# A change to a kernel

A Trainium2 kernel in Tile. Each change is traced through the code before it is run; then its result is given, and at the end why.

## The inputs

From the reference program:

~~~python
D_MODEL = 2048
BATCH = 1
SEQ = 512
DEPTH = 1
NSA_HEADS = 8
NSA_KV_GROUPS = 2
NSA_HG = NSA_HEADS // NSA_KV_GROUPS
NSA_DK = 128
NSA_WIDTH = NSA_HEADS * NSA_DK
KV_W = NSA_KV_GROUPS * NSA_DK
CMP_BLOCK = 32
CMP_STRIDE = 16
SEL_BLOCK = 64
SEL_TOPN = 16
WINDOW = 512
Q_BLOCK = 128
FORCE = 1e4
NEG = -1e30
RET_HEADS = 4
RET_DK = 256
RET_DV = 256
RET_WIDTH = RET_HEADS * RET_DV
RET_CHUNK = 128
ROPE_BASE = 10000.0
GN_EPS = 1e-6
MIX_WIDTH = NSA_WIDTH + RET_WIDTH
T5_BUCKETS = 32
T5_MAX_DIST = 128
D_FF = 4 * D_MODEL
NORM_EPS = 1e-6
IN_SIZES = [NSA_WIDTH, 6 * KV_W, 3 * NSA_HEADS, RET_HEADS * RET_DK, RET_HEADS * RET_DK, RET_WIDTH, RET_WIDTH]
D_IN = sum(IN_SIZES)
IN_OFFSETS = np.cumsum(IN_SIZES)[:-1].tolist()
kernel_name = "hymba_nsa_retention_sandwich_block"
_drawn_inputs = setup_inputs
def setup_inputs(seed: int = 0) -> dict:
    key = jax.random.key(seed)
    ks = jax.random.split(key, 20)
    f32 = jnp.float32
    def nrm(k, shape, scale):
        return jax.random.normal(k, shape, f32) * scale
    def gain(k):
        return 1.0 + nrm(k, (DEPTH, D_MODEL), 0.05)
    LDK = CMP_BLOCK * NSA_DK
    return {
        "x": nrm(ks[0], (BATCH, SEQ, D_MODEL), 1.0),
        "norm_mix_pre": gain(ks[1]),
        "w_in": nrm(ks[2], (DEPTH, D_MODEL, D_IN), D_MODEL ** -0.5),
        "cmp_pe_k": nrm(ks[3], (DEPTH, CMP_BLOCK, NSA_DK), 0.1),
        "cmp_w1_k": nrm(ks[4], (DEPTH, LDK, NSA_DK), LDK ** -0.5),
        "cmp_b1_k": nrm(ks[5], (DEPTH, NSA_DK), 0.02),
        "cmp_w2_k": nrm(ks[6], (DEPTH, NSA_DK, NSA_DK), NSA_DK ** -0.5),
        "cmp_pe_v": nrm(ks[7], (DEPTH, CMP_BLOCK, NSA_DK), 0.1),
        "cmp_w1_v": nrm(ks[8], (DEPTH, LDK, NSA_DK), LDK ** -0.5),
        "cmp_b1_v": nrm(ks[9], (DEPTH, NSA_DK), 0.02),
        "cmp_w2_v": nrm(ks[10], (DEPTH, NSA_DK, NSA_DK), NSA_DK ** -0.5),
        "t5_bias": nrm(ks[11], (T5_BUCKETS, NSA_HEADS), 0.2),
        "w_out": nrm(ks[12], (DEPTH, MIX_WIDTH, D_MODEL), MIX_WIDTH ** -0.5),
        "norm_mix_post": gain(ks[13]),
        "norm_mlp_pre": gain(ks[14]),
        "w_up": nrm(ks[15], (DEPTH, D_MODEL, D_FF), D_MODEL ** -0.5),
        "w_down": nrm(ks[16], (DEPTH, D_FF, D_MODEL), D_FF ** -0.5),
        "norm_mlp_post": gain(ks[17]),
    }
def setup_inputs(seed=0):
    import zlib
    import numpy as np
    out = dict(_drawn_inputs(seed))
    spreads = {}
    factors = {'cmp_pe_k': 8.0, 'cmp_b1_k': 56.422, 'cmp_b1_v': 7.102}
    for name, (base, spread) in spreads.items():
        noise = np.random.default_rng([zlib.crc32(name.encode()), seed]).standard_normal(out[name].shape)
        drawn = base * np.exp(spread * noise) if base else spread * noise
        out[name] = __import__('jax').numpy.asarray(drawn.astype(out[name].dtype))
    for name, factor in factors.items():
        out[name] = (out[name] * factor).astype(out[name].dtype)
    return out
~~~

## The kernel

This version passes the check below. Parts that the changes do not touch are left out, as marked.

~~~python
from collections import deque
from contextlib import ExitStack
import numpy as np
import concourse.bass as bass
import concourse.tile as tile
from concourse import mybir
from concourse._compat import with_exitstack
F32 = mybir.dt.float32
F32R = mybir.dt.float32r
AF = mybir.ActivationFunctionType
ALU = mybir.AluOpType
AX = mybir.AxisListType.X
P = 128
S = 512
NT = S // P
DM = 2048
KT = DM // P
DFF = 4 * DM
HA, NG, DK = 8, 2, 128
HR, DR = 4, 256
NCMP, STRIDE, CBLK = 31, 16, 32
NEG = -1e30
EPS = 1e-6
KC = 2
NSLAB = KT // KC
RD = 640
LAST = 384
OFF_KV = HA * DK
OFF_GATE = OFF_KV + 6 * NG * DK
OFF_QR = OFF_GATE + 3 * HA
# ... lines 31 to 33 left out
def shape_constants():
# ... lines 35 to 45 left out
    hot = np.zeros((33, 640), f)
    for m in range(640):
        d = S - 1 - m
        hot[bucket[d] if d >= 0 else 32, m] = 1.0
    misc = np.zeros((P, P + 1), f)
    misc[:, :P] = np.eye(P, dtype=f)
    misc[:, P] = np.arange(P) >= CBLK - 1
    return {"c_rot": rot, "c_dec": dec, "c_hot": hot, "c_misc": misc}
class Side:
    def __init__(self):
        self.units, self.a, self.b = [], 0, 0
        self.ga = self.gb = None
    def add(self, a, b, ready=lambda: True, ready_b=lambda: True):
        self.units.append((a, b, ready, ready_b))
    def first(self):
        while self.a < len(self.units) and self.a <= self.b + 1:
            if self.ga is None:
                if not self.units[self.a][2]():
                    return False
                self.ga = self.units[self.a][0]()
            if next(self.ga, "end") != "end":
                return True
            self.ga, self.a = None, self.a + 1
        return False
    def second(self):
        while self.b < self.a:
            if self.gb is None:
                if not self.units[self.b][3]():
                    return False
                self.gb = self.units[self.b][1]()
            if next(self.gb, "end") != "end":
                return True
            self.gb, self.b = None, self.b + 1
        return False
    def step(self):
        b = self.second()
        return self.first() or b
    def drain(self, units=None, firsts=0):
        while self.b < (len(self.units) if units is None else units) or self.a < firsts:
# ... lines 85 to 87 left out
def block_kernel(ctx: ExitStack, tc: tile.TileContext, x, norm_mix_pre, w_in, cmp_pe_k, cmp_w1_k, cmp_b1_k,
                 cmp_w2_k, cmp_pe_v, cmp_w1_v, cmp_b1_v, cmp_w2_v, t5_bias, w_out, norm_mix_post, norm_mlp_pre,
                 w_up, w_down, norm_mlp_post, c_rot, c_dec, c_hot, c_misc, out):
# ... lines 91 to 95 left out
    keep = ctx.enter_context(tc.tile_pool(name="keep", bufs=1))
    wctx = ExitStack()
    wr = wctx.enter_context(tc.tile_pool(name="wr", bufs=3, side="right"))
    dram = ctx.enter_context(tc.tile_pool(name="dram", bufs=1, space=bass.MemoryType.DRAM))
    mmctx, pctx = ExitStack(), ExitStack()
    mm = mmctx.enter_context(tc.tile_pool(name="mm", bufs=4, space=PS))
    pp = pctx.enter_context(tc.tile_pool(name="pp", bufs=1, space=PS, side="right"))
    misc = keep.tile([P, P + 1 + NT], F32, name="misc")
    ident = misc[:, :P]
    rowok = misc[:, P:P + 1]
    mhalf = misc[:, P + 1:]
    Hh = keep.tile([P, KT, S], F32R, name="Hh")
    Hl = keep.tile([P, KT, S], F32R, name="Hl")
    g3T = keep.tile([P, KT], F32, name="g3T")
    keep.tile([P, 8], F32, name="gap_h")
    mixd = dram.tile([DM, S], F32, name="mixd")
    ud = dram.tile([7, DFF // 512, P, 512], F32, name="ud")
    def split(hi, lo, src):
        nc.scalar.copy(hi, src)
        nc.vector.tensor_sub(lo, src, hi.bitcast(F32))
    def rows_of(t):
        return slice(t * P, (t + 1) * P)
    def wide(g, c0, n):
        return bass.AP(tensor=g.tensor, offset=g.offset + c0, ap=[[0, P], [1, n]])
    def mm3(ps, ah, al, bh, bl, first, last, more=False):
        nc.tensor.matmul(ps, ah, bh, start=first, stop=False, skip_group_check=more)
        nc.tensor.matmul(ps, ah, bl, start=False, stop=False, skip_group_check=more)
        nc.tensor.matmul(ps, al, bh, start=False, stop=last, skip_group_check=more)
    def inv_root(dst, ss, tmp, n, scale):
        nc.vector.tensor_scalar(tmp, ss, scale, EPS, op0=ALU.mult, op1=ALU.add)
        nc.gpsimd.tensor_tensor(dst, tmp, mhalf[:, :n], op=ALU.pow)
    def bank(tag, bufs=1):
        return pp.tile([P, S], F32, name=tag, tag=tag, bufs=bufs)
    class Slab:
        def __init__(self, w, row, cols, pool, scale=None):
            self.w, self.row, self.cols, self.pool, self.scale = w, row, cols, pool, scale
        def fetch(self, raw=None):
            self.raw = wr.tile([P, KC, S], F32, name="raw") if raw is None else raw
            n = 0
            for c0, c in self.cols:
                nc.sync.dma_start(self.raw[:, :, n:n + c], self.w[self.row:self.row + KC * P, c0:c0 + c].rearrange(
                    "(k p) n -> p k n", p=P))
                n += c
        def load(self):
            if not hasattr(self, "raw"):
                self.fetch()
            raw, n = self.raw, sum(c for _, c in self.cols)
            pool, width = self.pool()
            if pool is wp:
                hi, lo = (pool.tile([P, SL + 64], F32R, name=name)[:, :SL].rearrange("p (k n) -> p k n", k=KC)
# ... lines 146 to 161 left out
    def feat_major(slabs, nf, done, pool=None, before=None):
        ps = []
        def step(s):
            def work():
                if before:
                    before(s)
                if s == 0:
                    ps.extend((pool or mm).tile([P, S], F32, name="mm") for _ in range(nf))
# ... lines 170 to 180 left out
    def tok_major(slabs, width, done, pool=None, A=None, before=None):
        ah, al = A or (Hh, Hl)
        ps = []
        def step(s):
            def work():
                if before:
                    before(s)
                if s == 0:
                    ps.extend((pool or mm).tile([P, S], F32, name="mm") for _ in range(NT))
                sb = slabs[s]
                for t in range(NT):
                    for kk in range(KC):
                        k = s * KC + kk
                        mm3(ps[t][:, :width], ah[:, k, rows_of(t)], al[:, k, rows_of(t)], sb.hi[:, kk, :],
                            sb.lo[:, kk, :], k == 0, k == len(slabs) * KC - 1)
                    if s == len(slabs) - 1:
                        done(t, ps[t])
                    yield
            return work
        return [([slabs[s]], step(s)) for s in range(len(slabs))]
# ... lines 201 to 216 left out
    SPLIT = (11, 21, 11, 12, 11, 22, 11)
    ORDER = (0, 2, 1, 4, 3, 5, 6)
    SL = 1024
    class Ring:
        def __init__(self, *views):
            self.views = list(views)
        def take(self):
            self.views.append(self.views.pop(0))
            return self.views[-1]
    def halved(r):
        return [r[:, :SL], r[:, SL:]]
    class Feed:
        def __init__(self, phases, halves, ahead, tight, pool, place):
            self.phases, self.free, self.ahead, self.lent = phases, halves, ahead, []
            self.tight, self.pool, self.place = tight, pool, place
            self.room = SL + (64 if pool is wp else 128)
# ... lines 233 to 241 left out
        def by_dma(self, i):
            g, prod, _ = self.phases[i]
            return prod == 3 or prod == 6 and g in self.tight
        def late_sum(self, i):
            g, prod, source = self.phases[i]
            to, by = ADD[prod]
            src = source(by)
            k = src.shape[1] // 2
            for h in range(2):
                nc.gpsimd.dma_start(self.R[g, to, h].rearrange("p (k n) -> p k n", k=k), src[:, h * k:(h + 1) * k],
                                    accum_op=ALU.add)
        def load(self, most=99):
            while most and self.loads and self.free and self.loads[0][-1] <= self.n // 2 + self.ahead:
                most -= 1
                g, q, h, source, _ = self.loads.pop(0)
                r = self.R[g, q, h] = self.free.pop(0)
                src = source(q)
                k = src.shape[1] // 2
                nc.sync.dma_start(r.rearrange("p (k n) -> p k n", k=k), src[:, h * k:(h + 1) * k])
        def low(self):
            if self.held is None:
                return
            hi, lo, src, i, s = self.held
            nc.vector.tensor_sub(lo, src, hi.bitcast(F32))
            self.ready[2 * i + s] = (hi, lo)
            self.held = None
            for q in (11, 12, 21, 22):
                if self.last.get((self.phases[i][0], q)) == i:
                    r = self.R.pop((self.phases[i][0], q, s))
                    if all(r is not o for o in self.lent):
                        self.free.append(r)
        def advance(self):
# ... lines 274 to 278 left out
            g, prod, _ = self.phases[i]
# ... lines 280 to 282 left out
            src = self.R[g, SPLIT[prod], s]
            o = self.place(g, prod, s)
            hi = self.pool.tile([P, self.room], F32R, name="whi")[:, o:o + SL]
            lo = self.pool.tile([P, self.room], F32R, name="wlo")[:, o:o + SL]
            nc.scalar.copy(hi, src)
            self.low()
            self.held = hi, lo, src, i, s
# ... lines 290 to 294 left out
        def slab(self):
# ... lines 296 to 300 left out
            return self.ready.pop(self.at - 1)
# ... lines 302 to 304 left out
        def add(self, slabs, work):
            self.todo.append((self.at + slabs, work))
# ... lines 307 to 312 left out
    side = Side()
    class Driver:
        def __init__(self):
            self.steps, self.at = [], 0
        def run(self, upto=None, ahead=2, pump=None):
            upto = len(self.steps) if upto is None else upto
            while self.at < upto:
                need, work = self.steps[self.at]
                for sb in need:
                    self.load(sb)
                self.ahead(ahead)
                self.at += 1
                for c, _ in enumerate(work()):
                    if pump:
                        pump(c)
# ... lines 328 to 330 left out
        def ahead(self, n):
            i = self.at + 1
            while n > 0 and i < len(self.steps):
                for sb in self.steps[i][0]:
# ... lines 335 to 338 left out
    drv = Driver()
    gw = wctx.enter_context(tc.tile_pool(name="gapw", bufs=1, side="right"))
    gat = gw.tile([P, NT * 3 * HA + 48], F32, name="gat")[:, :NT * 3 * HA].rearrange("p (t h) -> p t h", t=NT)
    wp = wctx.enter_context(tc.tile_pool(name="wp", bufs=3, side="right"))
    pool_a = lambda: (wp, S)
    actx, rctx, ictx, xctx = ExitStack(), ExitStack(), ExitStack(), ExitStack()
    xp = xctx.enter_context(tc.tile_pool(name="start", bufs=1))
    def x_load(t, q):
        if q == 0:
            xts[t] = xp.tile([P, DM], F32, name="xt", tag="P", bufs=2)
# ... lines 349 to 351 left out
    ones = xp.tile([1, P], F32, name="ones")
# ... lines 353 to 356 left out
    g1 = xp.tile([1, DM], F32, name="g1", tag="P", bufs=2)
# ... lines 358 to 361 left out
    gb = xp.tile([P, DM], F32, name="gb", tag="big")
    def gain(q):
        c = slice(q * 512, (q + 1) * 512)
        ps = mm.tile([P, S], F32, name="mm")
        nc.tensor.matmul(ps, ones, g1[:, c], start=True, stop=True)
        return lambda: nc.vector.tensor_copy(gb[:, c], ps)
    def transposed(h, q, t):
        pt = bank("PT", 2)
        pt4 = pt.rearrange("p (j n) -> p j n", j=4)
        for j in range(4):
            nc.tensor.transpose(pt4[:, j, :], h[:, j * P:(j + 1) * P], ident)
        split(Hh[:, 4 * q:4 * q + 4, rows_of(t)], Hl[:, 4 * q:4 * q + 4, rows_of(t)], pt4)
    def x_square(t, q):
        if q == 0:
            hx[t] = xp.tile([P, DM if t % 2 else NG * 32 + DM], F32, name="h", tag="qT" if t % 2 else "kT")
            sx[t] = xp.tile([P, 8], F32, name="st", bufs=2)
# ... lines 378 to 385 left out
    vd = dram.tile([2, P, NT, 2, NG * DK], F32R, name="vd")
    def v_done(b, vst):
        def done(t, ps):
            g = gat[:, t, :]
            if b == 0:
                nc.scalar.activation(g, ps[:, NG * DK:NG * DK + 3 * HA], AF.Exp, scale=-1.0)
            v = vst().rearrange("p (a n) -> p a n", a=2)
            split(v[:, 0, :], v[:, 1, :], ps[:, :NG * DK])
            nc.gpsimd.dma_start(vd[:, :, t, b, :].rearrange("a p n -> p a n"), v)
            if b == 0:
                nc.vector.tensor_scalar_add(g, g, 1.0)
                nc.vector.reciprocal(g, g)
                if t == 0:
                    gc = g.rearrange("p (h b) -> p h b", b=3)[:, :, 0]
                    nc.vector.tensor_scalar_mul(gc, gc, rowok)
        return done
    ectx = ExitStack()
    ep = ectx.enter_context(tc.tile_pool(name="early", bufs=NSLAB, reuse_waits="tile"))
# ... lines 404 to 409 stand in the diff
    for q in (2, 3):
        c = slice(q * 512, (q + 1) * 512)
        nc.sync.dma_start(gb[:, c], wide(norm_mix_pre, q * 512, 512))
    v0[2].fetch()
    x_load(1, 0)
    x_load(1, 1)
    for i in range(3, NSLAB):
        v0[i].fetch(wp.tile([P, SL + 64], F32, name="raw", tag="whi" if i % 2 else "wlo")[:, :SL].rearrange(
            "p (k n) -> p k n", k=KC))
        if i in (3, 4):
            x_load(1, i - 1)
    for q in range(4):
        x_square(0, q)
# ... lines 423 to 431 left out
    for n in range(4 * NT):
# ... lines 433 to 441 left out
            x_scaled(scaled // 4, scaled % 4)
            scaled += 1
        if n < 2:
            v0[2 * n + 2].load()
            v0[2 * n + 3].load()
        if q < 2 and t + 1 < NT:
            x_square(t + 1, 2 * q)
            x_square(t + 1, 2 * q + 1)
        if q == 2 and t + 2 < NT:
            for i in range(4):
                x_load(t + 2, i)
        if n == 3:
            v1[0].fetch()
# ... lines 455 to 460 stand in the diff
        next(products, None)
        if q == 0:
# ... lines 463 to 476 stand in the diff
            h, c0 = q // 10 - 1, INC[n][q % 10 - 1]
            return w_in[h * 1024:(h + 1) * 1024, c0:c0 + 256].rearrange("(k p) n -> p k n", p=P)
        return source
    iearly = [(0, 0), (1, 0), (0, 1), (1, 1), (2, 0), (0, 2), (2, 1)]
    iphases = [((n, p) if p < 2 else n, p, in_source(n)) for n, p in iearly]
    iphases += [(n, p, in_source(n)) for n in range(len(INC)) for p in ORDER if (n, p) not in iearly]
    def in_place(g, p, s):
        return 56 if isinstance(g, int) and p == 6 and s else 16
    ifeed = Feed(iphases, more, 3, [], wp, in_place)
    ilater = Later()
    IA = [tuple(H[:, 0:8, 0:256] for H in (Hh, Hl)), tuple(H[:, 8:16, 0:256] for H in (Hh, Hl)),
          (sv[0], sv[1]), (sv[2], sv[3]), (sv[4], sv[5]), (sv[6], sv[7]),
          tuple(H[:, 8:16, 256:512] for H in (Hh, Hl))]
    def in_sums():
        add, sub = nc.vector.tensor_add, nc.vector.tensor_sub
# ... lines 492 to 505 left out
        def both(p, make):
# ... lines 507 to 512 left out
            for c in range(2):
                nc.scalar.copy(his[c][0], vs[c])
# ... lines 515 to 517 left out
        vs = [ip.tile([P, SL], F32, name="db", bufs=2).rearrange("p (k n) -> p k n", k=4) for _ in range(2)]
# ... lines 519 to 523 left out
    def in_done(n, p, ps):
        z = istate.setdefault(n, {})
        ps = ps.rearrange("p (f n) -> p f n", f=2)
        def part(i, j):
            return z[j].rearrange("p (f n) -> p f n", f=2)[:, :, i * 256:(i + 1) * 256]
        def store(j):
            nc.scalar.dma_start(pd[n, j], z[j])
        if p == 0:
            z[0] = ip.tile([P, SL], F32, name="da", bufs=3)
            nc.scalar.copy(part(1, 0), ps)
        elif p == 1:
            nc.scalar.copy(part(0, 0), ps)
        elif p == 2:
            z[1] = ip.tile([P, SL], F32, name="db", bufs=2)
            nc.scalar.copy(part(0, 1), ps)
# ... lines 539 to 549 left out
    def groups():
        sets = []
        for i, (g, p, _) in enumerate(iphases):
            n = g if isinstance(g, int) else g[0]
            more = p in (1, 6)
            if more:
                ps = held_in.pop((n, p))
# ... lines 557 to 560 left out
            for s in range(2):
                hi, lo = ifeed.slab()
                if s == 0 and sets:
                    in_done(*sets.pop())
                ilater.step()
                hi, lo = (v.rearrange("p (k n) -> p k n", k=4) for v in (hi, lo))
                xh, xl = IA[p]
                for f in range(2):
                    for kk in range(4):
                        k = 4 * s + kk
                        o = ps[:, f * 256:(f + 1) * 256]
                        start, last = k == 0 and not f and not more, k == 7 and f == 1
                        mm3(o, hi[:, kk, rows_of(f)], lo[:, kk, rows_of(f)], xh[:, k, :], xl[:, k, :], start, last,
                            more)
                    yield
            sets.append((n, p, ps))
        yield
# ... lines 578 to 584 stand in the diff
    drv.run(3, pump=sums)
    ifeed.load(4)
    drv.run(len(drv.steps) - 2, pump=sums)
    raws = [wr.tile([P, KC, S], F32, name="raw").rearrange("p k n -> p (k n)") for _ in range(3)]
# ... lines 589 to 598 stand in the diff
                next_up[i].fetch()
            raws = []
        if ifeed.at == 2 * len(iphases) and not hasattr(next_up[0], "hi"):
            next_up[0].load()
    assert not raws
# ... lines 604 to 632 stand in the diff
    kT = ap.tile([P, NG * 32 + DM], F32, name="kT")
    kS = kT[:, :NG * (32 + S)].rearrange("p (g n) -> p g n", g=NG)
    kW = kT[:, NG * (32 + S):].rearrange("p (g n) -> p g n", g=NG)
    nc.vector.memset(kS[:, :, 31:32], 0.0)
    vch = ap.tile([NCMP, NG * DK], F32R, name="vch")
    vcl = ap.tile([NCMP, NG * DK], F32R, name="vcl")
    def kv_load():
# ... lines 640 to 661 stand in the diff
        yield
        hid = bank("oT")
# ... lines 664 to 673 stand in the diff
        nc.vector.tensor_add(b1s[:, 1:2], b1s[:, 0:1], pt[:, 64:65])
        z = ap.tile([P, S], F32, name="z", tag="pl", bufs=2)[:DK, :252].rearrange("p (a n) -> p a n", a=4)
        nc.vector.tensor_scalar_add(z[:, 0, :], pt[:, :63], b1s[:, 1:2])
        nc.vector.tensor_mul(z[:, 1, :], z[:, 0, :], z[:, 0, :])
        nc.vector.tensor_scalar(z[:, 1, :], z[:, 1, :], 0.044715, 1.0, op0=ALU.mult, op1=ALU.add)
        nc.vector.tensor_mul(z[:, 1, :], z[:, 1, :], z[:, 0, :])
        nc.scalar.activation(z[:, 2, :], z[:, 1, :], AF.Exp, scale=-2.0 * float(np.sqrt(2.0 / np.pi)))
        yield
        nc.vector.tensor_scalar_add(z[:, 2, :], z[:, 2, :], 1.0)
        nc.vector.reciprocal(z[:, 2, :], z[:, 2, :])
        nc.vector.tensor_mul(z[:, 3, :], z[:, 0, :], z[:, 2, :])
        yield
        o = bank("PT", 2)
        if i == 0:
            nc.tensor.matmul(o[:, :63], w2s, z[:, 3, :], start=True, stop=True)
            for g in range(NG):
                nc.vector.tensor_copy(kS[:, g, :NCMP], o[:, g * 32:g * 32 + NCMP])
        else:
            for g in range(NG):
                nc.tensor.matmul(o[:NCMP, g * DK:(g + 1) * DK], z[:, 3, g * 32:g * 32 + NCMP], w2s,
                                 start=True, stop=True)
            split(vch, vcl, o[:NCMP, :NG * DK])
        yield
    QT, BT = {}, {}
    Vh = ap.tile([P, NT, 2, NG * DK], F32R, name="Vh")
    Vl = ap.tile([P, NT, 2, NG * DK], F32R, name="Vl")
    def k_load():
        nc.gpsimd.dma_start(kS[:, :, 32:], pd[G_K, 0].rearrange("p (g n) -> p g n", g=NG))
        nc.gpsimd.dma_start(kW, pd[G_K, 1].rearrange("p (g n) -> p g n", g=NG))
# ... lines 703 to 712 stand in the diff
        for p in range(0, P, RB):
            nc.gpsimd.dma_start(BT[g][p:p + RB], bass.AP(
                tensor=rd.tensor, offset=rd.offset + g * 4 * RB * RD + P - 1 - p,
                ap=[[RD - 1, RB], [RB * RD, 4], [1, S]]))
    def nsa_unit(g, i, pr):
        L = (i + 1) * P
        nv = 7 + 8 * i
        qs = rows_of(i)
        gs = slice(g * DK, (g + 1) * DK)
        own = {}
        def scores():
            Pt = ap.tile([P, 4, S], F32, name="Pt", tag="P", bufs=2)
            Pc = ap.tile([P, 2, 32], F32, name="Pc", bufs=2)
            st = ap.tile([P, 18], F32, name="nst", bufs=2)
            own.update(Pt=Pt, Pc=Pc)
            negm, sums, sc = (st[:, 6 * a:6 * a + 6] for a in range(3))
            c0 = 415 - 128 * i
            def compressed(hh, src):
                nc.vector.scalar_tensor_tensor(Pc[:, hh, :nv], src, scale,
                                               BT[g][:, 2 * pr + hh, c0:c0 + 16 * (nv - 1) + 1:16],
                                               op0=ALU.mult, op1=ALU.add)
            def score(b, hh):
                h = 2 * pr + hh
                sps = bank("S")
                c = 32 if b == 0 and i < NT - 1 else 0
                k = kW[:, g, :L] if b else kS[:, g, 32 - c:32 + L]
                nc.tensor.matmul(sps[:, :c + L], QT[g][:, h, qs], k, start=True, stop=True)
# ... lines 740 to 743 left out
            if i == NT - 1:
                cps = bank("S")
                for hh in range(2):
                    nc.tensor.matmul(cps[:, hh * 32:hh * 32 + nv], QT[g][:, 2 * pr + hh, qs], kS[:, g, :nv],
                                     start=True, stop=True)
                for hh in range(2):
                    compressed(hh, cps[:, hh * 32:hh * 32 + nv])
                yield
            for b in range(2):
                for hh in range(2):
                    score(b, hh)
                    if b and hh == 0:
                        nc.vector.tensor_reduce(negm[:, 0:2], Pc[:, :, :nv], axis=AX, op=ALU.max, negate=True)
                        nc.vector.tensor_reduce(negm[:, 2:4], Pt[:, 0:2, :L], axis=AX, op=ALU.max, negate=True)
                    if b == 0 or hh == 0:
# ... lines 759 to 765 stand in the diff
                dst = Pc[:, e, :nv] if e < 2 else Pt[:, e - 2, :L]
                nc.scalar.activation(dst, dst, AF.Exp, bias=negm[:, e:e + 1], scale=1.0, accum_out=sums[:, e:e + 1])
            yield
            def scaled():
                nc.vector.reciprocal(sums, sums)
                h0 = 3 * (4 * g + 2 * pr)
                nc.vector.tensor_mul(sc.rearrange("p (b h) -> p b h", h=2), sums.rearrange("p (b h) -> p b h", h=2),
                                     gat[:, i, h0:h0 + 6].rearrange("p (h b) -> p b h", b=3))
                for e in (2, 3, 4, 5, 0, 1):
                    dst = Pc[:, e, :nv] if e < 2 else Pt[:, e - 2, :L]
                    nc.vector.tensor_scalar_mul(dst, dst, sc[:, e:e + 1])
            own["scaled"] = scaled
        def mix():
# ... lines 779 to 781 left out
            oT = bank("oT")
            held = {}
            for j in range(i + 4):
                if j >= 2:
                    ph, pl = held[j - 2]
                    if j - 2 <= i:
                        for b in range(2):
                            bs = slice(b * 256, (b + 1) * 256)
                            mm3(oT[:, :256], Vh[:, j - 2, b, gs], Vl[:, j - 2, b, gs], ph[:, bs], pl[:, bs],
                                j == 2 and b == 0, False)
                    else:
                        mm3(oT[:, :256], vch[:nv, gs], vcl[:nv, gs], ph[:nv, :256], pl[:nv, :256], False, True)
                if j <= i + 1:
                    pt = bank("PT", 2)
                    ph = ap.tile([P, 512], F32R, name="ph", bufs=2)
                    pl = ap.tile([P, 512], F32R, name="pl", bufs=2)
                    if j <= i:
                        for e in range(4):
                            nc.tensor.transpose(pt[:, e * P:(e + 1) * P], Pt[:, e, rows_of(j)], ident)
                        split(ph, pl, pt)
                    else:
                        for hh in range(2):
                            nc.tensor.transpose(pt[:nv, hh * P:(hh + 1) * P], Pc[:, hh, :nv], ident)
                        split(ph[:nv, :256], pl[:nv, :256], pt[:nv, :256])
                    held[j] = (ph, pl)
                yield
            os_ = ap.tile([P, 2, P], F32, name="os")
            nc.scalar.copy(os_, oT[:, :256].rearrange("p (h q) -> p h q", h=2))
            hr = (4 * g + 2 * pr) * DK
            nc.scalar.dma_start(mixd[hr:hr + 2 * DK, qs].rearrange("(h p) q -> p h q", p=P), os_)
        return scores, mix
    RT = {}
    def qk_done(h):
        def done(f, ps):
            if f == 0:
                RT["qk", h] = rp.tile([P, 4, S], F32, name="QK")
            nc.scalar.copy(RT["qk", h][:, f, :], ps)
        return done
    def vg_done(h):
        def done(t, ps):
# ... lines 822 to 824 left out
            nc.scalar.copy(RT["v", h][:, t, :], ps[:, :DR])
            nc.scalar.copy(RT["g", h][:, t, :], ps[:, DR:])
        return done
    AT0 = [0, 512, 896, 1152]
    def ret_unit(h):
        def scores():
# ... lines 831 to 848 left out
            for j in range(NT):
                n = S - j * P
                sps = bank("S")
# ... lines 852 to 856 left out
        def outs():
# ... lines 858 to 864 left out
            def place(i, n):
                pt = bank("PT", 2)
                for d in range(2):
                    nc.tensor.transpose(pt[:, rows_of(d)], n[:, rows_of(d)], ident)
                pt2 = pt[:, :256].rearrange("p (h q) -> p h q", h=2)
                if h == HR - 1:
                    split(Hh[:, KT - 2:, rows_of(i)], Hl[:, KT - 2:, rows_of(i)], pt2)
                    return
                os_ = rp.tile([P, 2, P], F32, name="ros")
                nc.scalar.copy(os_, pt2)
                r0 = HA * DK + h * DR
# ... lines 876 to 879 left out
            for i in range(NT):
                o = bank("oT")
# ... lines 882 to 893 left out
                yield
                if i + 1 < NT:
                    gate(i + 1)
                held = (i, n)
                yield
            yield
            place(*held)
            yield
        return scores, outs
    def proj(cols, done, tok=False):
        sl = next_up if cols[0][0] == OFF_QR else slabs_of(w_in, cols, pool_a)
        n = sum(c for _, c in cols)
        drv.steps += tok_major(sl, n, done) if tok else feat_major(sl, n // P, done)
# ... lines 907 to 923 stand in the diff
    for u in range(8):
        if u == 4:
            side.add(*ret_unit(0), after(2), after(3))
        side.add(*nsa_unit(0, u // 2, u % 2))
# ... lines 928 to 940 stand in the diff
    actx.close()
    fp = ctx.enter_context(tc.tile_pool(name="ffn", bufs=1, reuse_waits="tile"))
    Y = fp.tile([P, NT, DM], F32, name="Y")
    st = [fp.tile([P, 16], F32, name=f"st{t}") for t in range(NT)]
    mx = ExitStack()
    mxp = mx.enter_context(tc.tile_pool(name="mix", bufs=3, reuse_waits="tile"))
    def mix_fetch(s):
        raw = mxp.tile([P, KC, S], F32, name="mraw")
        nc.scalar.dma_start(raw, mixd[s * KC * P:(s + 1) * KC * P, :].rearrange("(k p) n -> p k n", p=P))
        return raw
    def mix_load(s):
        split(Hh[:, s * KC:(s + 1) * KC, :], Hl[:, s * KC:(s + 1) * KC, :], mraw[s])
    def mix_done(n, c0, width):
        def done(t, ps):
            if t == 0:
                done.g = fp.tile([P, 416], F32, name="g2", tag="g")
                nc.gpsimd.dma_start(done.g[:, :width], wide(norm_mix_post, c0, width))
            jk = fp.tile([P, S], F32, name="jk", tag="jk")
            nc.scalar.activation(jk[:, :width], ps[:, :width], AF.Square, accum_out=st[t][:, n:n + 1])
            nc.vector.tensor_mul(Y[:, t, c0:c0 + width], ps[:, :width], done.g[:, :width])
        return done
    NB = 4
    WB = (DM - LAST) // NB
    for n in range(NB):
# ... lines 965 to 979 stand in the diff
    mp = mctx.enter_context(tc.tile_pool(name="mid", bufs=1, reuse_waits="tile"))
    gr = rsctx.enter_context(tc.tile_pool(name="gapr", bufs=1))
    gr.tile([P, 40], F32, name="gap_r")
    rs = rsctx.enter_context(tc.tile_pool(name="res", bufs=NSLAB, reuse_waits="tile"))
    pool_r = lambda: (rs, LAST)
# ... lines 985 to 991 stand in the diff
    rw = ctx.enter_context(tc.tile_pool(name="raws", bufs=1, side="right", reuse_waits="tile"))
    low1, xrow, low0 = (rw.tile([P, 2048], F32, name=n) for n in ("low1", "xrow", "low0"))
    hp = ctx.enter_context(tc.tile_pool(name="hilo", bufs=3, side="right", reuse_waits="tile"))
    xh = mp.tile([P, 2048], F32, name="xh")
    Y4 = Y.rearrange("p t (k n) -> p k t n", n=P)
    Yf = Y.rearrange("p t n -> p (t n)")
    Hhf, Hlf = (H.rearrange("p k n -> p (k n)") for H in (Hh, Hl))
    later = Later()
    xt = [xrow[:, c:c + 512] for c in range(0, 2048, 512)]
    def x_fetch(t, q):
        if t < NT:
            nc.sync.dma_start(xt[q], x[rows_of(t), q * 512:(q + 1) * 512])
# ... lines 1004 to 1021 left out
    def x1_out(t):
# ... lines 1023 to 1034 left out
        for q in range(4):
            pt = ptp.tile([P, S], F32, name="PT")
            pt4 = pt.rearrange("p (j n) -> p j n", j=4)
            for j in range(4):
                nc.tensor.transpose(pt4[:, j, :], h[q][:, j * P:(j + 1) * P], ident)
            ks = slice(4 * q, 4 * q + 4)
            if t >= 2 and q % 2:
                for j in range(4):
                    k = 4 * q + j
                    nc.scalar.activation(Y4[:, k, t, :], pt4[:, j, :], AF.Copy, scale=g3T[:, k:k + 1])
            else:
                nc.vector.tensor_tensor(Y4[:, ks, t, :], pt4, g3T[:, ks, None].to_broadcast([P, 4, P]), op=ALU.mult)
# ... lines 1047 to 1051 left out
    def x1_sums(pair):
        a11, a12, a21, a22 = (Y[:, t, c:c + 1024] for t in (pair, 2 + pair) for c in (0, 1024))
        held = []
        def rest():
            for hi, lo, src in held:
                nc.vector.tensor_sub(lo, src, hi.bitcast(F32))
            held.clear()
        for dst, a, b, op, to in ((a22, a21, a22, ALU.subtract, 2), (a21, a11, a21, ALU.subtract, 3),
# ... lines 1060 to 1063 left out
            nc.vector.tensor_tensor(dst, a, b, op=op)
            src = dst.rearrange("p (k n) -> p k n", k=8)
            nc.scalar.copy(hi, src)
            rest()
            held.append((hi, lo, src))
# ... lines 1069 to 1072 left out
    def beside(mainly, every, work):
        work = iter(work)
        for c, _ in enumerate(mainly):
            if c % every == every - 1:
                next(work, None)
        for _ in work:
# ... lines 1079 to 1084 left out
    NBLK = DFF // 512
# ... lines 1086 to 1091 left out
    NPRO = 4
    early = [(b + n, p) for b in range(0, NPRO, 2) for p in (0, 1) for n in (0, 1)] + [(NPRO, 0)]
    blocks = [b for i in range(NPRO) for b in (i, NPRO + i)] + list(range(2 * NPRO, NBLK))
    phases = [((b, p), p, up_source(b)) for b, p in early]
    phases += [(b, p, up_source(b)) for b in blocks for p in ((1, 2, 5, 4, 3, 6) if b <= NPRO else ORDER)
# ... lines 1097 to 1099 left out
    def dn_source(c, nb):
        def source(q):
            h, j = q // 10 - 1, q % 10 - 1
            r0, c0 = h * 4096 + c * 512, nb * 1024 + j * 512
            return w_down[r0:r0 + 512, c0:c0 + 512].rearrange("(k p) n -> p k n", p=P)
# ... lines 1105 to 1109 left out
    state = [{} for _ in range(NBLK)]
    class Banks:
# ... lines 1112 to 1116 left out
        def take(self, g, p):
            group = g if not isinstance(g, int) and g[0] == "down" else g if isinstance(g, int) else g[0]
            if self.chained(g, p) and p in (1, 6):
                self.now = self.held.pop((group, p))
                self.free.append(self.now[0])
                return self.now[1], True
            pool = self.free.pop(0)
# ... lines 1124 to 1135 left out
    def up_done(b, p, ps):
        z, v2 = state[b], lambda v: v.rearrange("p (f n) -> p f n", f=2)
        ps = ps[:, :, :256]
# ... lines 1139 to 1142 left out
        if p == 0:
            z["p0"] = fp.tile([P, S], F32, name="p0", tag="jk") if b == NPRO else tmp.take()
            nc.scalar.copy(v2(z["p0"]), ps)
# ... lines 1146 to 1154 left out
        elif p == 2:
# ... lines 1156 to 1162 left out
            nc.scalar.copy(v2(z["v"]), ps)
        elif p == 5 and b <= NPRO:
            z["c12"] = tmp.take()
            nc.scalar.copy(v2(z["c12"]), ps)
# ... lines 1167 to 1185 left out
        else:
# ... lines 1187 to 1189 left out
            def sums():
# ... lines 1191 to 1197 left out
            later.add(2, sums)
    sets = []
    def up(n0, n1, xa):
        for i in range(n0, n1):
            g, p, _ = phases[i]
            b = g if isinstance(g, int) else g[0]
            ps, more = banks.take(g, p)
            for s in range(2):
                hi, lo = feed.slab()
                if s == 0 and sets:
                    up_done(*sets.pop())
# ... lines 1209 to 1218 left out
    def primed():
        for _ in range(3):
# ... lines 1221 to 1237 left out
    sxp = sctx.enter_context(tc.tile_pool(name="sums", bufs=1, reuse_waits="tile"))
# ... lines 1239 to 1242 left out
    feed.lent = [prp.tile([P, SL], F32, name=f"pre{i}") for i in range(6)]
# ... lines 1244 to 1248 left out
        assert not any(r is o for r in feed.R.values() for o in feed.lent)
# ... lines 1250 to 1268 left out
    for n, _ in enumerate(up(0, len(early), XA)):
# ... lines 1270 to 1273 left out
    for _ in work:
# ... lines 1275 to 1277 left out
    for _ in up(len(early), last, XA):
        pass
    ua = [tuple(H[:, c:c + SL] for H in (Hhf, Hlf)) for c in range(16, 16 + 7 * SL, SL)]
    stage, stage0 = Ring(*(Y[:, t, c:c + SL] for t in (1, 3) for c in (0, SL))), Ring(xh[:, :SL], xh[:, SL:])
    def u_operand(c, p):
        r = (stage if c else stage0).take()
        nc.sync.dma_start(r.rearrange("p (b n) -> p b n", b=2), ud[p, 2 * c:2 * c + 2].rearrange("b p n -> p b n"))
        later.add(3, lambda: nc.scalar.copy(ua[p][0], r))
# ... lines 1286 to 1290 left out
    def spare():
        if vec or slow:
            (vec or slow).pop(0)()
    def flush(*lists):
        for todo in lists:
            while todo:
                todo.pop(0)()
# ... lines 1298 to 1300 left out
    def gained(nb, q, v, ts):
        g = g4[:, None, cols(nb, q % 10 - 1)]
        nc.vector.tensor_tensor(v[:, ts], v[:, ts], g.to_broadcast([P, ts.stop - ts.start, S]), op=ALU.mult)
# ... lines 1304 to 1332 left out
    def dn_done(c, nb, p, ps):
        e = E[nb]
        if c == 0:
            nc.scalar.copy(e[p], ps)
# ... lines 1337 to 1340 left out
        add, sub = nc.vector.tensor_add, nc.vector.tensor_sub
# ... lines 1342 to 1358 left out
        elif p == 3:
            while len(vec) > 1:
                vec.pop(0)()
# ... lines 1362 to 1392 left out
    def down():
        for i, (g, p, _) in enumerate(phases[nup:]):
            _, c, nb = g
# ... lines 1396 to 1399 left out
            for s in range(2):
                while len(slabs) <= (1 if final else s):
                    slabs.append([v.rearrange("p (k n) -> p k n", k=2) for v in feed.slab()])
                if s == 0 and sets2:
                    dn_done(*sets2.pop())
                if s == 0 and i == 0:
                    up_done(*sets.pop())
# ... lines 1407 to 1426 left out
        dn_done(*sets2.pop())
    for n, _ in enumerate(up(last, nup, XA)):
# ... lines 1429 to 1432 left out
    pairs = [[accp.tile([P, 2 * SL], F32, name=f"two{i}") for i in range(2)],
             [xh, accp.tile([P, 2 * SL], F32, name="two2")]]
    E = []
    for nb in range(2):
        e = {p: accp.tile([P, SL], F32, name=f"acc{nb}{p}") for p in (0, 3, 4)}
# ... lines 1438 to 1442 left out
_INS = ['x', 'norm_mix_pre', 'w_in', 'cmp_pe_k', 'cmp_w1_k', 'cmp_b1_k', 'cmp_w2_k', 'cmp_pe_v', 'cmp_w1_v',
        'cmp_b1_v', 'cmp_w2_v', 't5_bias', 'w_out', 'norm_mix_post', 'norm_mlp_pre', 'w_up', 'w_down',
# ... lines 1445 to 1460 left out
~~~

## The check

Each version is built for the chip and then run in the instruction-level simulator with its race detector on. The run must end, and the outputs must be finite and agree with the reference within bounds. A version can fail by a data race, a semaphore race, a deadlock, NaN or inf, wrong values, a read of memory that it has not written, or a refusal by the build. The simulator fills memory that was never written with NaN and refuses most reads of bytes that still belong to an earlier tile. Tile gives a tile its slot at its first write; tiles of one tag take their slots in the order in which the code first writes them, while other ready work may be reordered; a deadlock over slots is found when the kernel is built.

## Change 1, to the kernel above

~~~diff
--- before.py
+++ after.py
@@ -404,6 +404,22 @@
     v0 = slabs_of(w_in, [(OFF_KV + 768, NG * DK), (OFF_GATE, 3 * HA)], lambda: (ep, NG * DK + 3 * HA))
     first = tok_outer(v0, NG * DK + 3 * HA, v_done(0, lambda: xp.tile([P, S], F32R, name='vst')))
     v1 = slabs_of(w_in, [(OFF_KV + 1280, 256)], pool_a)
+    hot = xp.tile([33, 640], F32, name="hot")
+    tbl = xp.tile([33, HA], F32, name="tbl")
+    nc.vector.memset(tbl[32:33, :], NEG)
+    g3r = xp.tile([KT, P], F32, name="g3r")
+    RB = 16
+    rd = dram.tile([HA, RB, RD], F32, name="rd")
+    def bias_table():
+        rsb = xp.tile([HA, 640], F32, name="rsb")
+        for c0, n, b in ((0, 512, "S"), (512, 128, "oT")):
+            ps = bank(b)
+            nc.tensor.matmul(ps[:HA, :n], tbl, hot[:, c0:c0 + n], start=True, stop=True)
+            nc.vector.tensor_copy(rsb[:, c0:c0 + n], ps[:HA, :n])
+        nc.gpsimd.dma_start(rd, rsb[:, None, :].to_broadcast([HA, RB, RD]))
+        pt = bank("PT", 2)
+        nc.tensor.transpose(pt[:, :KT], g3r, ident[:KT, :KT])
+        nc.vector.tensor_copy(g3T, pt[:, :KT])
     gains = [gain(q) for q in range(2)]
     v0[0].fetch()
     v0[1].fetch()
@@ -455,6 +471,10 @@
             v1[1].fetch()
         if n == 8:
             v1[2].fetch()
+        if n == 9:
+            for dst, src in ((hot, c_hot), (tbl[0:32, :], t5_bias),
+                             (g3r, norm_mlp_pre.rearrange("o (k p) -> (o k) p", p=P))):
+                nc.gpsimd.dma_start(dst, src)
         if n in (7, 11):
             v1[n // 11].load()
         next(products, None)
@@ -463,14 +483,15 @@
             products = first[t][1]()
     for _ in products:
         pass
+    bias_table()
     ectx.close()
     xctx.close()
     ip = ictx.enter_context(tc.tile_pool(name="groups", bufs=1, reuse_waits="tile"))
     ip.tile([P, 32], F32, name="gap_i")
     sv = [ip.tile([P, 8, 2 * P], F32R, name=f"sv{i}") for i in range(8)]
     more = [ip.tile([P, SL], F32, name=f"half{i}") for i in range(5)]
-    INC = [(OFF_KV, OFF_KV + 256), (OFF_KV + 512, OFF_KV + 1024), (0, 256), (512, 768)]
-    G_KV, G_K, G_Q0, G_Q1 = range(4)
+    INC = [(OFF_KV, OFF_KV + 256), (OFF_KV + 512, OFF_KV + 1024), (0, 256)]
+    G_KV, G_K, G_Q0 = range(3)
     pd = dram.tile([len(INC), 2, P, SL], F32, name="pd")
     def in_source(n):
         def source(q):
@@ -578,7 +599,13 @@
         in_done(*sets.pop())
         for _ in range(3):
             ilater.step()
-    drv.steps += tok_major(v1, 256, v_done(1, lambda: ip.tile([P, SL], F32R, name="vst", tag="da", bufs=3)[:, :S]))
+    vsts = []
+    def vst():
+        if not vsts:
+            v = ip.tile([P, SL], F32R, name="vst", tag="da", bufs=3)
+            vsts.extend((v[:, :S], v[:, S:]))
+        return vsts.pop(0)
+    drv.steps += tok_major(v1, 256, v_done(1, vst))
     work = in_sums()
     sums = lambda c: next(work, None) if c % 2 else None
     drv.run(2, pump=sums)
@@ -589,10 +616,11 @@
     ifeed.free += raws
     for _ in range(3):
         ifeed.advance()
-    drv.run(pump=sums)
+    drv.run(len(drv.steps) - 1, pump=sums)
+    drv.run()
     next_up = slabs_of(w_in, [(OFF_QR, DR), (OFF_KR, DR)], pool_a)
     for n, _ in enumerate(groups()):
-        if n % 2:
+        if n % 2 or n % 8 == 0:
             next(work, None)
         if raws and not ifeed.loads and all(any(r is f for f in ifeed.free) for r in raws):
             for i in range(3):
@@ -604,29 +632,8 @@
     ictx.close()
     ap = actx.enter_context(tc.tile_pool(name="att", bufs=1, reuse_waits="tile"))
     rp = rctx.enter_context(tc.tile_pool(name="ret", bufs=1, side="right", reuse_waits="tile"))
-    hot = ap.tile([33, 640], F32, name="hot", tag="P", bufs=2)
-    nc.gpsimd.dma_start(hot, c_hot)
-    tbl = ap.tile([33, HA], F32, name="tbl")
-    nc.vector.memset(tbl[32:33, :], NEG)
-    nc.gpsimd.dma_start(tbl[0:32, :], t5_bias)
-    g3r = ap.tile([KT, P], F32, name="g3r")
-    nc.gpsimd.dma_start(g3r, norm_mlp_pre.rearrange("o (k p) -> (o k) p", p=P))
     rot = rp.tile([P, 2, S], F32, name="rot")
     nc.gpsimd.dma_start(rot, c_rot)
-    RB = 16
-    rd = dram.tile([HA, RB, RD], F32, name="rd")
-    def bias_table():
-        rsb = ap.tile([HA, 640], F32, name="rsb", tag="P", bufs=2)
-        for c0, n in ((0, 512), (512, 128)):
-            ps = bank("S")
-            nc.tensor.matmul(ps[:HA, :n], tbl, hot[:, c0:c0 + n], start=True, stop=True)
-            nc.vector.tensor_copy(rsb[:, c0:c0 + n], ps[:HA, :n])
-            yield
-        nc.gpsimd.dma_start(rd, rsb[:, None, :].to_broadcast([HA, RB, RD]))
-        pt = bank("PT", 2)
-        nc.tensor.transpose(pt[:, :KT], g3r, ident[:KT, :KT])
-        nc.vector.tensor_copy(g3T, pt[:, :KT])
-        yield
     def nothing():
         return iter(())
     KV = {}
@@ -640,22 +647,24 @@
         for j in range(2):
             KV[j] = ap.tile([P, NG * S + CBLK], F32, name="KV", tag="P", bufs=2)
             nc.gpsimd.dma_start(KV[j][:, :NG * S], pd[G_KV, j])
-    def compress(i):
+    CP = {}
+    def compress_load(i):
         pe, w1, b1, w2 = ((cmp_pe_k, cmp_w1_k, cmp_b1_k, cmp_w2_k), (cmp_pe_v, cmp_w1_v, cmp_b1_v, cmp_w2_v))[i]
-        if not i:
-            kv_load()
-        kv = KV[i]
         pes = ap.tile([P, S], F32, name="pes", tag="ph", bufs=2)[:CBLK, :DK]
-        nc.sync.dma_start(pes, pe[0])
-        b1s = ap.tile([DK, 2], F32, name="b1s")
-        nc.sync.dma_start(b1s[:, 0:1], b1.rearrange("o n -> n o"))
+        nc.gpsimd.dma_start(pes, pe[0])
+        b1s = ap.tile([DK, 2], F32, name="b1s", bufs=2)
+        nc.gpsimd.dma_start(b1s[:, 0:1], b1.rearrange("o n -> n o"))
         w2s = ap.tile([P, S], F32, name="w2s", tag="pl", bufs=2)[:DK, :DK]
-        nc.sync.dma_start(w2s, w2[0])
+        nc.gpsimd.dma_start(w2s, w2[0])
         w1s = [ap.tile([P, 16, DK], F32, name="w1s", tag=("qT", "big")[c]) for c in range(2)]
         for c in range(2):
-            nc.sync.dma_start(w1s[c], w1[0][c * 16 * P:(c + 1) * 16 * P, :].rearrange("(l p) n -> p l n", p=P))
+            nc.gpsimd.dma_start(w1s[c], w1[0][c * 16 * P:(c + 1) * 16 * P, :].rearrange("(l p) n -> p l n", p=P))
+        CP[i] = pes, b1s, w2s, w1s
+    def compress(i):
+        for _ in range(2 if i else 5):
             yield
-            yield
+        kv = KV[i]
+        pes, b1s, w2s, w1s = CP[i]
         pt = bank("PT", 2)
         nc.tensor.transpose(pt[:, :CBLK], pes, ident[:CBLK, :CBLK])
         nc.scalar.copy(kv[:, NG * S:], pt[:, :CBLK])
@@ -664,10 +673,14 @@
         for l in range(CBLK):
             nc.tensor.matmul(hid[:65, :DK], kv[:, l:l + STRIDE * 64 + 1:STRIDE], w1s[l // 16][:, l % 16, :],
                              start=l == 0, stop=l == CBLK - 1)
-            if l % 8 == 7:
+            if l % 8 == 7 and l < CBLK - 1:
                 yield
         hs = ap.tile([P, S], F32, name="hs", tag="ph", bufs=2)[:65, :DK]
         nc.scalar.copy(hs, hid[:65, :DK])
+        if not i:
+            compress_load(1)
+        else:
+            v_load()
         yield
         pt = bank("PT", 2)
         nc.tensor.transpose(pt[:, :65], hs, ident[:65, :65])
@@ -703,10 +716,14 @@
     def v_load():
         for a, v in enumerate((Vh, Vl)):
             nc.gpsimd.dma_start(v.rearrange("p t b n -> p (t b n)"), vd[a].rearrange("p t b n -> p (t b n)"))
-    def q_load(g):
-        QT[g] = ap.tile([P, 4, S], F32, name="qT", tag="qT")
+    def q_load():
+        QT[0] = ap.tile([P, 4, S], F32, name="qT", tag="qT")
         for j in range(2):
-            nc.gpsimd.dma_start(QT[g][:, 2 * j:2 * j + 2, :].rearrange("p f n -> p (f n)"), pd[(G_Q0, G_Q1)[g], j])
+            nc.gpsimd.dma_start(QT[0][:, 2 * j:2 * j + 2, :].rearrange("p f n -> p (f n)"), pd[G_Q0, j])
+    def q_done(f, ps):
+        if f == 0:
+            QT[1] = ap.tile([P, 4, S], F32, name="qT", tag="qT")
+        nc.scalar.copy(QT[1][:, f, :], ps)
     scale = DK ** -0.5
     def load_bias(g):
         BT[g] = ap.tile([P, 4, S], F32, name="BT", tag="big")
@@ -759,7 +776,6 @@
                         yield
             if g == 0 and i == NT - 1 and pr == 1:
                 load_bias(1)
-                q_load(1)
             nc.vector.tensor_reduce(negm[:, 4:6], Pt[:, 2:4, :L], axis=AX, op=ALU.max, negate=True)
             yield
             for e in range(6):
@@ -907,17 +923,19 @@
     for h in range(HR):
         proj([(OFF_QR + h * DR, DR), (OFF_KR + h * DR, DR)], qk_done(h))
         proj([(OFF_VR + h * DR, DR), (OFF_GR + h * DR, DR)], vg_done(h), tok=True)
+        if h == 1:
+            proj([(512, 512)], q_done)
     B = NSLAB
     two = lambda c: side.step() if c % 2 else None
     three = lambda c: side.step() if c else None
     every = lambda c: side.step()
     after = lambda n: (lambda: drv.at > n * B)
     def loads():
+        k_load()
         load_bias(0)
-        q_load(0)
+        q_load()
         for _ in range(6):
             yield
-    side.add(bias_table, nothing)
     side.add(lambda: compress(0), nothing)
     side.add(lambda: compress(1), nothing)
     side.add(loads, nothing)
@@ -928,13 +946,13 @@
     side.add(*ret_unit(1), after(4), after(5))
     for u in range(8):
         if u == 4:
-            side.add(*ret_unit(2), after(6), after(7))
-        side.add(*nsa_unit(1, u // 2, u % 2))
-    side.add(*ret_unit(3), after(8))
-    k_load()
-    v_load()
-    for blocks, units, firsts, pump in ((2, 0, 0, every), (3, 0, 0, three), (4, 8, 9, three), (5, 9, 0, three),
-                                        (6, 13, 14, three), (7, 14, 0, three), (8, 23, 23, every)):
+            side.add(*ret_unit(2), after(7), after(8))
+        side.add(*nsa_unit(1, u // 2, u % 2), after(6))
+    side.add(*ret_unit(3), after(9))
+    kv_load()
+    compress_load(0)
+    for blocks, units, firsts, pump in ((2, 0, 0, every), (3, 0, 0, three), (4, 7, 8, three), (5, 8, 0, three),
+                                        (6, 11, 12, three), (7, 12, 13, three), (8, 13, 0, three), (9, 22, 22, three)):
         drv.run(blocks * B - 1, pump=pump)
         side.drain(units, firsts)
         drv.run(blocks * B, pump=pump)
@@ -965,15 +983,15 @@
         drv.steps += tok_major(slabs_of(w_out, [(n * WB, WB)], pool_a), WB, mix_done(n, n * WB, WB))
     mraw = {s: mix_fetch(s) for s in range(3)}
     for s in range(NSLAB):
-        drv.run(8 * B + s + 1, pump=lambda c: side.first() if c % 2 else None)
+        drv.run(9 * B + s + 1, pump=lambda c: side.first() if c % 2 else None)
         if s:
             mix_load(s - 1)
             if s + 2 < NSLAB - 1:
                 mraw[s + 2] = mix_fetch(s + 2)
     mx.close()
-    drv.run(10 * B - 1, pump=lambda c: side.second() if c % 2 else None)
+    drv.run(11 * B - 1, pump=lambda c: side.second() if c % 2 else None)
     side.drain()
-    drv.run(12 * B)
+    drv.run(13 * B)
     rctx.close()
     pctx.close()
     mctx, rsctx = ctx, ExitStack()
@@ -985,7 +1003,7 @@
     wend = slabs_of(w_out, [(NB * WB, LAST)], pool_r)
     for s in range(NSLAB):
         wend[s].load()
-        drv.run(12 * B + s + 1)
+        drv.run(13 * B + s + 1)
     wctx.close()
     ptp = ctx.enter_context(tc.tile_pool(name="ptp", bufs=2, space=PS, side="right"))
     pr0 = ctx.enter_context(tc.tile_pool(name="pr0", bufs=1, space=PS, side="right"))
~~~

### Trace

**1. The hunks, in order.**
- Hunk 1: `hot`, `tbl`, `g3r` and `rsb` move into pool `xp`. `bias_table` becomes a plain function using banks "S", "oT" and "PT". `rd` is created earlier.
- Hunk 2: at `n == 9` three gpsimd DMAs fill those tiles.
- Hunk 3: `bias_table()` runs before `xctx.close()`. `INC` drops its fourth entry, so `pd` has 3 groups.
- Hunk 4: `vst` hands out halves of a "da" tile.
- Hunk 5: the last v step is unpumped, and `groups` pumps also at `n % 8 == 0`.
- Hunk 6: the old table code goes.
- Hunks 7 and 8: `compress_load(i)` is split from `compress(i)`. It fills tags "ph", "pl", "qT", "big" and `b1s` (now bufs=2). It is called for 1 inside `compress(0)`.
- Hunks 9 to 11: QT[1] comes from a projection through `q_done`.
- Hunks 12 to 15: the unit list, gates and block counts shift by one.

**2. The bias table.** `tbl[32:33]` is written by the memset and `tbl[0:32]` by the DMA at n = 9. `hot` and `g3r` are written there too. All come before `bias_table()`, which runs after the loop over 16 values of n. The two matmuls write `ps[:8, :512]` and `ps[:8, :128]`, each within one bank, in separate tags. `rsb` is filled over columns 0 to 639 before its DMA. `rd` is a pool tile, so the later `load_bias` read is ordered behind it as a tracked access. Growth is about 5.6 KiB in a pool whose total is not printed, so no sum can be formed.

**3. Paired vst tiles.** `v_done(1)` calls `vst()` for t = 0..3. The calls at t = 0 and 2 allocate, and those at t = 1 and 3 take `v[:, S:]`. Each half is 512 wide and is viewed as 2 x 256, matching `ps[:, :256]`. Two "da" tiles replace four, and the halves are disjoint.

**4. Are the sums late?** The final v step yields 4 times, so two `work` steps (c = 1, 3) are lost. `groups` regains one at n = 0 and one at n = 8. Each phase yields 4 times. The first summed operand, IA[2], belongs to phase 5, which starts at n = 20. By then 13 steps have run there, against 10 before, less the 2 lost: 11 against 10. The sums are not behind.

**5. Block numbers.** `drv.steps` already holds v1 as block 0. Then qk0 = 1, vg0 = 2, qk1 = 3, vg1 = 4, q = 5, qk2 = 6, vg2 = 7, qk3 = 8, vg3 = 9, and w_out fills 10 to 13. The mix loop at `9 * B + s + 1` therefore runs vg3, which still reads the old Hh slab s before `mix_load(s - 1)`. The later limits 11B, 13B and 13B+s+1 match.

**6. Is QT[1] written while QT[0] is still needed?** Tag "qT" has one slot. The units are compress 0 and 1, loads 2, nsa 3 to 6, ret0 7, nsa 8 to 11, ret1 12, nsa 13 to 16, ret2 17, nsa 18 to 21, ret3 22. `q_done` runs in step 47. Entry `(6, 11, 12, three)` runs to 47 and drains firsts to 12, so unit 11's scores have been written in code before step 47. Group 1 waits for `drv.at > 48`. Columns 512..1023 give four features of 128, which are heads 4 to 7. This part agrees.

**7. Retention tiles.** Step 31 (qk1) follows a >= 8, so ret0's scores are done. Step 39 (vg1) follows b >= 8. Step 55 (qk2) follows a >= 13, and step 63 (vg2) follows b >= 13. Step 71 (qk3) follows 22, 22. The gates after(7), after(8) and after(9) lie below the steps at which those units are drained.

**8. The tags of compress: do the live tiles fit?** `kv_load()` takes both "P" slots. `compress_load(0)` writes pes0 in "ph", w2s0 in "pl", w1s in "qT" and "big", and b1s0. In `compress(0)`, `hs` takes the second "ph" slot and is written by `nc.scalar.copy(hs, hid[:65, :DK])`. Then `if not i: compress_load(1)` runs:
- pes1 is the third "ph" tile. pes0's last reader is the transpose near the start of `compress(0)`, so its slot comes free.
- w1s for 1 needs "qT" and "big". Their old readers are the 32 matmuls into `hid`, all earlier. Free.
- b1s1 has its own second slot.
- w2s1 is the second "pl" tile: `w2s = ap.tile([P, S], F32, name="w2s", tag="pl", bufs=2)`. Its DMA is its first write.

**9. What comes next in tag "pl"?** After that call, still in `compress(0)`, comes `z = ap.tile([P, S], F32, name="z", tag="pl", bufs=2)`, first written by `nc.vector.tensor_scalar_add(z[:, 0, :], pt[:, :63], b1s[:, 1:2])`. The first-write order in "pl" is thus w2s0, w2s1, z0, over two slots.
- w2s0's reader is `nc.tensor.matmul(o[:, :63], w2s, z[:, 3, :], ...)`. It needs z0 finished, so w2s0 cannot be released before z0 is written.
- w2s1's reader is the matching matmul in `compress(1)`. It needs z1, a fourth "pl" tile, which is first written after z0.
- z0 needs one of those two slots.

**10. Can another order open the cycle?** z0 could precede w2s1 only if first writes within a tag were reordered, and they keep code order. `reuse_waits="tile"` creates no third slot. Before the change the order was w2s0, z0, w2s1, z1, with two live at a time. The change gave `b1s` bufs=2 for the overlap, but "pl" stays at 2. The cycle is z0 -> release of w2s0 -> matmul -> z0, with the other slot held for `compress(1)`.

**11. Remaining places.** In `compress(1)`, `v_load()` writes Vh and Vl before any `mix` reads them. `loads` writes kS columns 32 onward, disjoint from columns 0 to 30 that compress writes and from column 31 set by the memset. Neither adds a fault.

**12. Weighing.** The table move, the sums, the block counts and the QT hand-over agree with the code. The three tiles of tag "pl" that are live together in two slots lock on every schedule, and the cycle would be met while slots are assigned at build. Space in `xp` is the only other open point, and it cannot be summed. The forecast is a deadlock over the slots of "pl".

Verdict before the run: it deadlocks (chance of passing: 4 in 100).

### Result

The version deadlocked.

~~~text
DeadlockException: Deadlock detected!
Tile raw_2567 (needed by I-2568, InstDMACopy from kernel.py::136) is waiting for a slot of tag 'raw' (without tag= or offset=, a tile's tag is its name) of pool 'wr' (bufs=3); all of that tag's slots are held by raw_2399, raw_2437, raw_2505.
Tile z_2384 (needed by I-2385, InstTensorScalarPtr from kernel.py::689) is waiting for a slot of tag 'pl' of pool 'att' (bufs=2); all of that tag's slots are held by w2s_2235, w2s_2369.
Tile BT_2555 (needed by I-2556, InstDMACopy from kernel.py::731) is waiting for a slot of tag 'big' of pool 'att' (bufs=1); all of that tag's slots are held by w1s_2372.
If the tiles on a line above must be live at the same time, raise bufs= for their tag or give some of them another tag.
  line 1475, in kernel: with tile.TileContext(nc) as tc:
~~~

## Trying a fix

Steps 9 and 10 found this: `z_2384` waits in tag 'pl' (bufs=2) behind `w2s_2235` and `w2s_2369`. Writing `z` first restores w2s, z, w2s, z. Moving the call also leaves pool `att` its size. `BT_2555` waits for `w1s_2372`, a later-stage symptom; `raw_2567` likely follows too.

~~~diff
--- before.py
+++ after.py
@@ -678,8 +678,4 @@
         hs = ap.tile([P, S], F32, name="hs", tag="ph", bufs=2)[:65, :DK]
         nc.scalar.copy(hs, hid[:65, :DK])
-        if not i:
-            compress_load(1)
-        else:
-            v_load()
         yield
         pt = bank("PT", 2)
@@ -688,4 +684,8 @@
         z = ap.tile([P, S], F32, name="z", tag="pl", bufs=2)[:DK, :252].rearrange("p (a n) -> p a n", a=4)
         nc.vector.tensor_scalar_add(z[:, 0, :], pt[:, :63], b1s[:, 1:2])
+        if not i:
+            compress_load(1)
+        else:
+            v_load()
         nc.vector.tensor_mul(z[:, 1, :], z[:, 0, :], z[:, 0, :])
         nc.vector.tensor_scalar(z[:, 1, :], z[:, 1, :], 0.044715, 1.0, op0=ALU.mult, op1=ALU.add)
~~~

The second `w2s` now waits only for the matmul of `compress(0)`, whose `z` already has a slot and needs no load of the second set. In "ph" the order stays pes, hs, pes, hs, and no yield or tile is added. The remaining risk is a second fault that the deadlock hid, in the block counts, the hand-over of `QT[1]` or the early bias table; the printed counts agree, so success is likely. Chance of passing: 83 in 100.

The patched version passed the check.

The run confirms that the patched version builds and computes right values; it was not run on a chip. The patch cures the fault. It gives up some of the prefetch: the whole second set of loads comes one yield later in the code, and its `w2s` load, with the `w1s` loads behind it on gpsimd, waits for the first `compress` to finish with its own. `v_load()` moves one yield later too, which the cure did not need. The other hunks passed only together, so none is proven alone.

## Why change 1 failed

The rule that decides the case is that first writes within a tag keep code order, and a slot is free only after its holder's last use, here its last reader. The first half is stated in the check; the second is inferred, and it fits the slots that the message shows as held.

Before the change, the second `compress` made its loads itself, after the first had written its `z`. That kept them out of the way.

On a chip. The build stops while the instructions are being ordered, so no program exists and nothing reaches a chip.

The trace in hindsight. The trace found the real cause. Steps 8 to 10 decided it.

Step 1 is false in "Hunks 12 to 15": the diff has 14 hunks. Step 2 is slightly off in "about 5.6 KiB": `hot` 2560, `tbl` 32, `g3r` 512 and `rsb` 2560 bytes make 5664 bytes, or 5.5 KiB. Neither touches the verdict.

Step 4 names regained steps at n = 0 and n = 8; n = 16 is a third, which its total of 13 already counts.

The patched version's pass settles the open doubt about space in `xp`, and supports the block counts and the QT hand-over within the check. Step 4 rested partly on the body of `in_sums`, which is left out.

To carry over. When a change prefetches the next unit's operands inside the current unit, list each shared tag's tiles in first-write order and count those still live. A prefetched tile placed before a temporary that the current holder's last reader needs can lock the tag when no slot is left for that temporary.
